# A change to a kernel

A Trainium2 kernel in raw Bass. Each change is traced through the code before it is run; then its result is given, and at the end why.

## The inputs

From the reference program:

~~~python
D_MODEL = 1024
BATCH = 1
SEQ = 256
DEPTH = 2
CHUNK = 64
Q_BLOCK = 128
P_DIM = 256
MLA_HEADS = 8
MLA_NOPE = 64
MLA_ROPE = 32
MLA_V = 64
Q_LORA = 256
KV_LORA = 256
ROPE_BASE = 10000.0
SB_HEADS = 8
SB_DIM = 64
FOX_HEADS = 16
FOX_DIM = 64
D_FF = ((-(-8 * D_MODEL // 3)) + 255) // 256 * 256
DEEPNORM_ALPHA = (2.0 * DEPTH) ** 0.25
DEEPNORM_BETA = (8.0 * DEPTH) ** -0.25
N_EVEN = (DEPTH + 1) // 2
N_ODD = DEPTH // 2
IN_A = Q_LORA + KV_LORA + MLA_ROPE
IN_B = 3 * SB_HEADS * SB_DIM
IN_C = 3 * FOX_HEADS * FOX_DIM + FOX_HEADS
MIX_A = MLA_HEADS * MLA_V + SB_HEADS * SB_DIM
MIX_C = FOX_HEADS * FOX_DIM
DEPTH_2 = 1
D_MIX = D_MODEL
RET_HEADS = 4
RET_DK = 128
RET_DV = 128
RET_CHUNK = 128
NSA_HEADS = 8
NSA_KV_GROUPS = 2
NSA_HPG = NSA_HEADS // NSA_KV_GROUPS
NSA_DH = 64
CMP_LEN = 32
CMP_STRIDE = 16
CMP_HID = 256
SEL_BLOCK = 64
SEL_TOPN = 16
WINDOW = 512
FORCED_SCORE = 1e9
ROPE_THETA = 10000.0
PEER_HEADS = 8
PEER_NKEYS = 128
PEER_TOPK = 16
PEER_DQ = 256
def setup_inputs(seed=0):
    out = dict(first_inputs(seed))
    for name, value in second_inputs(seed + 1).items():
        if name != "x":
            out[name + "_2"] = value
    return out
def setup_inputs(seed=0):
    import zlib
    import numpy as np
    out = dict(_drawn_inputs(seed))
    spreads = {}
    factors = {'a_q_norm': 8.0,
     'a_kv_norm': 8.0,
     'ple_b_gate': 8.0,
     'b_ada_2': 3.448,
     'g_norm_mix_2': 8.0,
     'pe_cmp_k_2': 8.0,
     'pe_cmp_v_2': 8.0,
     'w_cmp_k1_2': 3.569,
     'b_cmp_k1_2': 8.0,
     'w_cmp_k2_2': 3.546,
     'b_cmp_v1_2': 40.966,
     'g_norm_ffn_2': 7.647,
     'g_norm_final_2': 7.789}
    for name, (base, spread) in spreads.items():
        noise = np.random.default_rng([zlib.crc32(name.encode()), seed]).standard_normal(out[name].shape)
        drawn = base * np.exp(spread * noise) if base else spread * noise
        out[name] = __import__('jax').numpy.asarray(drawn.astype(out[name].dtype))
    for name, factor in factors.items():
        out[name] = (out[name] * factor).astype(out[name].dtype)
    return out
~~~

## The kernel

This version passes the check below. Parts that the changes do not touch are left out, as marked.

~~~python
from contextlib import ExitStack
import numpy as np
import concourse.bass as bass
from concourse import mybir
F32 = mybir.dt.float32
F32R = mybir.dt.float32r
U32 = mybir.dt.uint32
ALU = mybir.AluOpType
ACT = mybir.ActivationFunctionType
AX = mybir.AxisListType
ENG = mybir.EngineType
P = 128
S = 256
NT = S // P
D = 1024
KD = D // P
HALF = 512
F = 2816
KF = F // P
ALPHA = 4.0 ** 0.25
# ... lines 21 to 26 left out
RH, RDK = 4, 128
NCB = (S - 32) // 16 + 1
CMPH = 256
NE = 128
PH = 8
TOPK = 16
LEAD = 32
RING = 3
AHEAD = 3
BODY = 2 * RING
# ... lines 37 to 39 left out
KEEP = {}
# ... lines 41 to 57 left out
class Lane:
    def __init__(self, nc, engine, name):
        self.e, self.sem, self.n, self.seen = engine, nc.alloc_semaphore(f"{name}_done"), 0, {}
    def did(self, instruction):
        instruction.then_inc(self.sem, 1)
        self.n += 1
        return (self.sem, self.n)
    def wait(self, *results):
        for r in results:
            if r is None:
                continue
            sem, value = r
            if self.seen.get(id(sem), 0) < value:
                self.e.wait_ge(sem, value)
                self.seen[id(sem)] = value
def build(nc, a, out, dbg=None):
# ... lines 74 to 76 left out
    T, C, V, G = pe.e, act.e, dve.e, pool.e
# ... lines 78 to 84 left out
    def sb(stack, name, shape, dt=F32):
        return stack.enter_context(nc.sbuf_tensor(name, shape, dt))
    def load(engine, dst, src, name):
        sem = nc.alloc_semaphore(f"ld_{name}")
        engine.dma_start(dst, src).then_inc(sem, 16)
        return (sem, 16)
    bank = [base.enter_context(nc.psum_tensor(f"bank{i}", [P, HALF], F32))[:, :] for i in range(8)]
# ... lines 92 to 99 left out
    mod = sb(base, "mod", [P, 6 * KD])
    ga2 = sb(base, "ga2", [P, D])
    gains = sb(base, "gains", [P, 2 * KD])
    nhalf = sb(base, "nhalf", [P, 4])
    ident = keep[:, slice(*KEEP["ident"])]
    iota = keep[:, slice(*KEEP["iota"])]
    ones = keep[:, slice(*KEEP["ones"])]
    def vcol(name, k=0, n=1):
        return vec[:, VEC[name][0] + k:VEC[name][0] + k + n]
    stream = a["stream"]
    pieces = stream.shape[0]
    landed = [nc.alloc_semaphore(f"piece_landed{i}") for i in range(RING)]
    s_high = nc.alloc_semaphore("piece_high")
    s_low = nc.alloc_semaphore("piece_low")
    s_used = nc.alloc_semaphore("piece_used")
    def load_piece(slot, q):
        src = stream[bass.ds(q, 1)].rearrange("a p n -> (a p) n")
        sp.dma_start(ring[slot][:, :], src).then_inc(landed[slot], 16)
# ... lines 118 to 129 left out
    def split(q, i=None, low=V):
        s, rounds = (0, 0) if i is None else (i * BODY, i * (BODY // RING))
# ... lines 132 to 135 left out
        C.activation(wh[q % AHEAD][:, :], ring[slot][:, :], ACT.Copy).then_inc(s_high, 1)
        low.wait_ge(s_high, s + (q + 1))
        low.tensor_tensor(wl[q % AHEAD][:, :], ring[slot][:, :], wh[q % AHEAD][:, :],
                          ALU.subtract).then_inc(s_low, 1)
    def piece_ops(q, s, products):
        T.wait_ge(s_low, s + (q + 1))
        products(wh[q % AHEAD], wl[q % AHEAD]).then_inc(s_used, 1)
    def step(products, low=V):
        q = pos["q"]
        piece_ops(q, 0, products)
        if q + AHEAD < pieces:
            split(q + AHEAD, low=low)
        pos["q"] = q + 1
        ada_step()
        return (s_used, q + 1)
    def mm3(o, left, right, start, stop):
        T.matmul(o, left[0], right[0], start=start, stop=False, skip_group_check=True)
        T.matmul(o, left[0], right[1], start=False, stop=False, skip_group_check=True)
        return T.matmul(o, left[1], right[0], start=False, stop=stop, skip_group_check=True)
    operand = {"ready": []}
# ... lines 156 to 162 stand in the diff
                for kk in range(min(per, nk - k0)):
# ... lines 164 to 169 stand in the diff
                                   (h[:, kk * width:(kk + 1) * width], l[:, kk * width:(kk + 1) * width]),
                                   k == 0, k == nk - 1)
                return last
            done = step(products)
        return done
    def feature_piece(dst, low=V):
        def products(h, l):
            for k in range(KD):
                need_x(k)
                last = mm3(dst, (h[:, k * P:(k + 1) * P], l[:, k * P:(k + 1) * P]),
                           (xh[:, k, :], xl[:, k, :]), k == 0, k == KD - 1)
            return last
        return step(products, low)
    ada = {"next": None, "turn": 0, "every": 2}
    def ada_step():
        n = ada["next"]
        ada["turn"] += 1
        if n is None or n > 6 * KD or not ada["every"] or ada["turn"] % ada["every"]:
            return
        if n < 6 * KD:
            act.wait(ada["done"][n - 2] if n >= 2 else None)
            C.dma_start(ada["tile"][n % 2][:, :], a["w_ada"][n]).then_inc(ada["sem"][n % 2], 16)
        if n >= 1:
            m = n - 1
            t = ada["tile"][m % 2]
            dve.wait((ada["sem"][m % 2], 16 * (m // 2 + 1)), ada["cond"])
            ada["done"].append(dve.did(V.tensor_tensor_reduce(
                out=t[:, :], in0=t[:, :], in1=ada["silu_c"][:, :], scale=1.0, scalar=0.0,
                op0=ALU.mult, op1=ALU.add, accum_out=mod[:, m:m + 1])))
        ada["next"] = n + 1
    def turn(src, dst_banks, ready):
        out = []
        for j in range(KD // 2):
            pe.wait(*ready[j])
            for kk in range(2):
                for t in range(NT):
                    k = 2 * j + kk
                    last = T.transpose(dst_banks[j][:, kk * S + t * P:kk * S + (t + 1) * P],
                                       src[:, t, k * P:(k + 1) * P], ident)
            out.append(pe.did(last))
        return out
    def split_banks(banks, turned, gain=None, bias=None, tmp=None):
        operand["ready"] = []
        highs = []
        for j in range(len(banks) + 1):
            if j < len(banks):
                if gain is None:
                    act.wait(turned[j])
                    src = banks[j][:, :].rearrange("p (a t) -> p a t", a=2)
                else:
# ... lines 220 to 223 left out
                    g = act.did(C.activation(tmp[:, k + 1, :], banks[j][:, S:2 * S], ACT.Identity, bias=bias(k + 1),
                                             scale=gain(k + 1)))
                    act.wait(g)
                    src = tmp[:, k:k + 2, :]
                highs.append((act.did(C.activation(xh[:, 2 * j:2 * j + 2, :], src, ACT.Copy)), src))
            if j > 0:
                i = j - 1
                hi, src = highs[i]
                dve.wait(hi)
                operand["ready"].append(dve.did(V.tensor_tensor(xl[:, 2 * i:2 * i + 2, :], src, xh[:, 2 * i:2 * i + 2, :],
                                                                ALU.subtract)))
# ... lines 235 to 242 left out
    def residual_and_stats(z, st, g, y, scale, banks):
        dve.wait(y)
        gs = slice(g * HALF, (g + 1) * HALF)
        for t in range(NT):
            m = dve.did(V.scalar_tensor_tensor(z[:, t, gs], x[:, t, gs], scale, banks[t][:, :], ALU.mult, ALU.add))
        dve.wait(m)
        for t in range(NT):
            s = dve.did(V.bn_stats(st[:, t, g, :], z[:, t, gs]))
        return s
# ... lines 252 to 278 left out
    def rope(dst, src, cos, sin, h, d, scope_tiles, ready, free=None):
# ... lines 280 to 286 left out
        dve.wait(*ready, free)
# ... lines 288 to 304 left out
    def deliver(j, b, done):
        src = b[:, :].rearrange("p (a t) -> p a t", a=2)
        act.wait(done)
        hi = act.did(C.activation(xh[:, 2 * j:2 * j + 2, :], src, ACT.Copy))
        dve.wait(hi)
        operand["ready"][j] = dve.did(V.tensor_tensor(xl[:, 2 * j:2 * j + 2, :], src, xh[:, 2 * j:2 * j + 2, :],
                                                      ALU.subtract))
    def softmax_heads(units, mask, scale, base, ready, before=(), own_banks=True):
        n = name("sm")
        scope = ExitStack()
# ... lines 315 to 318 left out
        sums = sb(scope, f"{n}_sum", [P, len(units), NT])
        rec = sb(scope, f"{n}_rec", [P, len(units), NT])
        masked, expd, normed, turned, moved, valued = {}, {}, {}, {}, {}, {}
        pe.wait(*ready)
        act.wait(*before)
        for st in range(len(units) + 4):
            ada_step()
            u = st
            if u < len(units):
# ... lines 328 to 347 left out
                expd[u] = act.did(C.activation(pr[u % 4][:, P:384], sc[u % 3][:, P:384], ACT.Exp,
                                               bias=nm[:, u, 1:2], accum_out=sums[:, u, 1:2]))
# ... lines 350 to 378 left out
            if 0 <= u < len(units):
# ... lines 380 to 382 left out
                if h % 4 == 0 and first and h >= 8:
                    pe.wait(operand["ready"][base // 2 + h // 4 - 2])
# ... lines 385 to 389 left out
    def pair_turn(dst, src, ready, banks, scale=1.0):
        done = {}
        for j in range(len(src) // 2):
            b = banks[j % len(banks)]
            pe.wait(*ready, done.get(j - len(banks)))
# ... lines 395 to 401 left out
            done[j] = act.did(C.activation(dst[0:rows, 2 * j:2 * j + 2, :],
                                           b[0:rows, :].rearrange("p (a t) -> p a t", a=2), ACT.Copy,
                                           scale=scale))
# ... lines 405 to 413 left out
    ada["sem"] = [nc.alloc_semaphore(f"ada_landed{i}") for i in range(2)]
# ... lines 415 to 424 left out
        operand["ready"].append(dve.did(V.tensor_tensor(xl[:, js, :], xt_f[:, js, :], xh[:, js, :], ALU.subtract)))
# ... lines 426 to 429 left out
    def load_behind(used, dst, src, nm_):
        G.wait_ge(s_used, used)
# ... lines 432 to 435 left out
    def debug(nm_, ap, ready):
        if dbg is not None and nm_ in dbg:
            sem = nc.alloc_semaphore(f"dbg_{nm_}")
            pool.wait(*ready)
            G.dma_start(dbg[nm_], ap).then_inc(sem, 16)
            for lane in lanes:
                lane.wait((sem, 16))
    def mixer_a():
        scope = ExitStack()
# ... lines 445 to 450 left out
        outer2, scope = scope, ExitStack()
# ... lines 452 to 487 left out
        for dst, b in ((sbq, bank[4:6]), (sbk, bank[6:8]), (sbv, bank[4:6])):
# ... lines 489 to 494 left out
            if dst is sbq:
# ... lines 496 to 505 left out
                for k in range(4):
                    dve.wait(turned[k // 2])
                    g = dve.did(V.tensor_scalar(cT[:, k, :], bank[k // 2][:, (k % 2) * S:(k % 2 + 1) * S],
                                                vcol("qkv_norm", k), None, ALU.mult))
                act.wait(g)
                h = act.did(C.activation(ch[:, :, :], cT[:, :, :], ACT.Copy))
                dve.wait(h)
                lo = dve.did(V.tensor_tensor(cl[:, :, :], cT[:, :, :], ch[:, :, :], ALU.subtract))
# ... lines 514 to 523 left out
        for t in range(NT):
            kc = pool.did(G.tensor_copy(ka[:, t, :, NOPE:QKD], kr_t[:, t:t + 1, :].broadcast_to([P, NH, ROPE])))
        pe.wait(lo)
        y = project((ch[:, 0:2, :], cl[:, 0:2, :]), 2, bank[0:2])
        act.wait(y)
        for t in range(NT):
            qn = act.did(C.activation(qa[:, t, :, 0:NOPE], bank[t][:, :].rearrange("p (h d) -> p h d", h=NH), ACT.Copy))
        pe.wait(sb_done)
        y = project((ch[:, 0:2, :], cl[:, 0:2, :]), 2, [bank[4][:, 0:256], bank[5][:, 0:256]], 256)
# ... lines 533 to 536 left out
        y = project((ch[:, 2:4, :], cl[:, 2:4, :]), 2, bank[6:8])
        act.wait(y)
        for t in range(NT):
            kn = act.did(C.activation(ka[:, t, :, 0:NOPE], bank[6 + t][:, :].rearrange("p (h d) -> p h d", h=NH), ACT.Copy))
        pe.wait(qn)
        y = project((ch[:, 2:4, :], cl[:, 2:4, :]), 2, bank[0:2])
        act.wait(y)
        for t in range(NT):
            vn = act.did(C.activation(va[:, t, :], bank[t][:, :], ACT.Copy))
        barrier()
        q1 = pair_turn(qT, [lambda t, h=h: qa[:, t, h, :] for h in range(NH)], [], bank[0:2])
        k1 = pair_turn(kT, [lambda t, h=h: ka[:, t, h, :] for h in range(NH)], [], bank[2:4])
        q2 = pair_turn(sqT, [lambda t, m=m: sbq[:, t, m * P:(m + 1) * P] for m in range(4)], [], bank[4:6], DH ** -0.5)
        k2 = pair_turn(skT, [lambda t, m=m: sbk[:, t, m * P:(m + 1) * P] for m in range(4)], [], bank[6:8])
        barrier()
# ... lines 552 to 558 stand in the diff
        softmax_heads([(h, qT[0:QKD, h, :], kT[0:QKD, h, :], [va[:, s, h * DH:(h + 1) * DH] for s in range(2)],
                        None, None, True, True) for h in range(NH)], cst("chunked"), QKD ** -0.5, 0, [q1, k1])
        az = sb(scope, "sb_a", [P, NH, 384])
        lz = sb(scope, "sb_l", [P, NH, 384])
        wz = [sb(scope, f"sb_w{i}", [P, 384]) for i in range(2)]
        spz, cum, left, valued, ex, ln = {}, {}, {}, {}, {}, {}
        pe.wait((act.sem, act.n), (dve.sem, dve.n), (pool.sem, pool.n))
        for h in range(NH):
            b = bank[h]
            rs = slice((h % 2) * DH, (h % 2) * DH + DH)
# ... lines 569 to 573 left out
            ab = act.did(C.activation(az[:, h, :], b[:, 0:384], ACT.Abs))
            act.wait(ab)
            ex[h] = act.did(C.activation(lz[:, h, :], az[:, h, :], ACT.Exp, scale=-1.0))
        for h0 in range(0, NH, 2):
            act.wait(ex[h0 + 1])
            ln[h0] = ln[h0 + 1] = act.did(C.activation(lz[:, h0:h0 + 2, :], lz[:, h0:h0 + 2, :], ACT.Ln, bias=1.0))
        for st in range(NH + 1):
            h = st
            if h < NH:
                dve.wait(ln[h])
                s1 = dve.did(V.scalar_tensor_tensor(az[:, h, :], bank[h][:, 0:384], 0.0, lz[:, h, :], ALU.max, ALU.add))
# ... lines 585 to 591 left out
            h = st - 1
            if h >= 0:
                dve.wait(cum[h])
                left[h] = dve.did(V.scalar_tensor_tensor(az[:, h, :], bank[h][:, 0:384], 0.0, cst("past_add"),
                                                         ALU.min, ALU.add))
                act.wait(left[h], valued.get(h - 2))
# ... lines 598 to 607 left out
        scope = ExitStack()
# ... lines 609 to 657 left out
    def ffn(z, st, scope, layer, before):
        hh = sb(scope, f"h_high{layer}", [P, KF, S], F32R)
        hl = sb(scope, f"h_low{layer}", [P, KF, S], F32R)
        sg = [sb(scope, f"silu{layer}_{i}", [P, S]) for i in range(3)]
        hf = [sb(scope, f"h_full{layer}_{i}", [P, S]) for i in range(3)]
        s_silu = nc.alloc_semaphore(f"silu_done{layer}")
        s_gate = nc.alloc_semaphore(f"gate_steps{layer}")
        q0 = pos["q"]
        def tile(u, i):
            n3 = 0 if i is None else i * 3
            s = 0 if i is None else i * BODY
            q = q0 + 2 * u
            ga, gb = bank[u % 3], bank[3 + u % 3]
            for piece, g in ((0, ga), (1, gb)):
                if piece == 0:
                    if i is not None or u >= 3:
                        T.wait_ge(s_gate, 3 * n3 + 3 * (u - 3) + 1 if i is not None else 3 * (u - 3) + 1)
                def products(h, l, g=g):
                    for k in range(KD):
                        if i is None:
                            need_x(k)
                        last = mm3(g[:, 0:S], (h[:, k * P:(k + 1) * P], l[:, k * P:(k + 1) * P]),
                                   (xh[:, k, :], xl[:, k, :]), k == 0, k == KD - 1)
                    return last
                piece_ops(q + piece, s, products)
                split(q + piece + AHEAD, i)
                if piece == 0:
                    C.wait_ge(s_used, s + (q + 1))
                    if i is not None or u >= 3:
                        C.wait_ge(s_gate, 3 * n3 + 3 * (u - 3) + 1)
# ... lines 688 to 694 left out
            V.tensor_tensor(hf[u % 3][:, :], sg[u % 3][:, :], gb[:, 0:S], ALU.mult).then_inc(s_gate, 1)
            V.wait_ge(s_gate, 3 * n3 + (3 * u + 1))
            row = u if i is None else bass.ds(n3 + u, 1)
            hrow = hh[:, row, :] if i is None else hh[:, row, :].rearrange("p a t -> p (a t)")
            lrow = hl[:, row, :] if i is None else hl[:, row, :].rearrange("p a t -> p (a t)")
            V.tensor_copy(hrow, hf[u % 3][:, :]).then_inc(s_gate, 1)
            V.wait_ge(s_gate, 3 * n3 + (3 * u + 2))
            V.tensor_tensor(lrow, hf[u % 3][:, :], hrow, ALU.subtract).then_inc(s_gate, 1)
        for u in range(3):
            tile(u, None)
        with nc.Fori(1, KF // 3, engines=(ENG.PE, ENG.Activation, ENG.DVE)) as i:
            for u in range(3):
                tile(u, i)
        for u in range(3 * (KF // 3), KF):
# ... lines 709 to 726 stand in the diff
        pll = sb(scope, f"p_l{layer}", [P, 2, S], F32R)
        pool.wait((dve.sem, dve.n), (act.sem, act.n), (pe.sem, pe.n))
        return pf, phh, pll, load(G, pf[:, :, :], a["p_fm"][layer], f"p{layer}")
    def ple(scope, layer, last_layer, loaded, x_done):
        pf, phh, pll, ld = loaded
        u = sb(scope, f"ple_u{layer}", [P, NT, D])
        act.wait(ld)
        h = act.did(C.activation(phh[:, :, :], pf[:, :, :], ACT.Copy))
        dve.wait(h)
        p_ready = dve.did(V.tensor_tensor(pll[:, :, :], pf[:, :, :], phh[:, :, :], ALU.subtract))
        sig = {}
        for g in range(2):
            y = project((xh, xl), KD, bank[2 * g:2 * g + 2])
            gs = slice(g * HALF, (g + 1) * HALF)
            for t in range(NT):
                dve.wait(y)
                b = dve.did(V.tensor_tensor(u[:, t, gs], bank[2 * g + t][:, :], rows[:, 4, gs], ALU.add))
                act.wait(b)
                sig[t, g] = act.did(C.activation(u[:, t, gs], u[:, t, gs], ACT.Sigmoid))
        pe.wait(p_ready)
        done = []
        for g in range(2):
            y = project((phh, pll), 2, bank[4 + 2 * g:6 + 2 * g])
            gs = slice(g * HALF, (g + 1) * HALF)
            for t in range(NT):
                dve.wait(y, sig[t, g], x_done)
                m = dve.did(V.tensor_tensor(u[:, t, gs], u[:, t, gs], bank[4 + 2 * g + t][:, :], ALU.mult))
                dve.wait(m)
                done.append(dve.did(V.tensor_tensor(x[:, t, gs], x[:, t, gs], u[:, t, gs], ALU.add)))
        if not last_layer:
            turned = turn(x, bank[0:4], [done[0:2], done[0:2], done[2:4], done[2:4]])
            done = [split_banks(bank[0:4], turned)]
        return done
    ada["next"] = None
    for layer, mixer in ((0, mixer_a), (1, mixer_c)):
        if layer == 1:
            pool.wait((dve.sem, dve.n))
            later["rows"] = load(G, rows[:, :, :], a["rows1"].unsqueeze(0).broadcast_to([P, 5, D]), "rows1")
        if layer == 1:
            ada["every"] = 2
        scope = ExitStack()
        mixer()
        ada["every"] = 0 if layer == 0 else 2
        z = sb(scope, f"z_mix{layer}", [P, NT, D])
        st = sb(scope, f"stats_mix{layer}", [P, NT, 2, 6])
        dve.wait(ld_x)
        for g in range(2):
            y = project((xh, xl), KD, bank[2 * g:2 * g + 2])
            sd = residual_and_stats(z, st, g, y, ALPHA, bank[2 * g:2 * g + 2])
        pool.wait(later["rows"])
        dve.wait(later["rows"])
        lo, xd = layer_norm_into_x(z, st, sd, f"ln1_g{layer}", f"ln1_b{layer}", (rows[:, 0, :], rows[:, 1, :]), scope)
        debug(f"ln1_{layer}", x[:, :, :], [xd])
        scope.close()
        ada["every"] = 2
        scope = ExitStack()
        z = sb(scope, f"z{layer}", [P, NT, D])
        st = sb(scope, f"stats{layer}", [P, NT, 2, 6])
        ple_operand = ple_load(scope, layer)
# ... lines 786 to 806 stand in the diff
        sq = sb(scope, f"{n}_sq", [P, NT, D])
        ss = sb(scope, f"{n}_ss", [P, NT])
        sv = sb(scope, f"{n}_sv", [P, NT])
        rr = sb(scope, f"{n}_rr", [P, NT])
        tmp = sb(scope, f"{n}_tmp", [P, KD, S])
# ... lines 812 to 814 left out
        s2 = dve.did(V.tensor_tensor_reduce(out=sq[:, 1, :], in0=x[:, 1, :], in1=x[:, 1, :], scale=1.0, scalar=0.0,
                                            op0=ALU.mult, op1=ALU.add, accum_out=ss[:, 1:2]))
        dve.wait(s, s2)
        e = dve.did(V.tensor_scalar(sv[:, :], ss[:, :], 1.0 / D, 1e-6, ALU.mult, ALU.add))
# ... lines 819 to 821 left out
        normed = [act.did(C.activation(sq[:, 0, :], x[:, 0, :], ACT.Copy, scale=rr[:, 0:1])),
# ... lines 823 to 825 left out
        return split_banks(banks, turned, lambda k: gains[:, which * KD + k:which * KD + k + 1],
                           lambda k: mod[:, shift + k:shift + k + 1], tmp)
    def row_of(row, dg, col):
        for k in range(KD):
            d_ = dve.did(V.tensor_scalar(dg[:, k, :], ident, mod[:, col + k:col + k + 1], None, ALU.mult))
        pe.wait(d_, (act.sem, act.n))
        for g in range(2):
            last = T.matmul(bank[6 + g][:, :], ones, dg[:, 4 * g:4 * g + 4, :].rearrange("p k n -> p (k n)"),
                            start=True, stop=True)
        b = pe.did(last)
        act.wait(b)
        for g in range(2):
            c = act.did(C.activation(row[:, g * HALF:(g + 1) * HALF], bank[6 + g][:, :], ACT.Copy))
        return row, c
    scope = ExitStack()
    rms_operand(scope, 0, [(dve.sem, dve.n)], bank[4:8])
    release()
    scope.close()
# ... lines 844 to 850 stand in the diff
    rk = sb(inner, "rk", [P, NT, HALF])
    rv = sb(inner, "rv", [P, NT, HALF])
    rg = sb(inner, "rg", [P, NT, HALF])
    nq = sb(inner, "nq", [P, NT, HALF])
    kdup = {n: sb(inner, f"kdup_{n}", [P, NT, 2, 2, DH]) for n in ("kc", "vc", "ks", "kw")}
# ... lines 856 to 862 left out
    freed = {}
    rotated = {}
    rd = None
    for n, (dst, kind) in enumerate(((rq, "r"), (rk, "r"), (rv, None), (rg, "silu"), (nq, "n"))):
        b = bank[2 * (n % 3):2 * (n % 3) + 2]
# ... lines 868 to 874 stand in the diff
                rd, freed[n] = rope(dst[:, t, :].rearrange("p (h d) -> p h d", h=h),
                                    b[t][:, :].rearrange("p (h d) -> p h d", h=h),
                                    tab(f"cos_{kind}", t, d), tab(f"sin_{kind}", t, d), h, d, rtab, [y], rd)
                rotated[n] = rd
            else:
                act.wait(y)
                freed[n] = act.did(C.activation(dst[:, t, :], b[t][:, :], ACT.Silu if kind else ACT.Copy))
    b = bank[4:6]
    pe.wait(freed[2])
    y = project((xh, xl), KD, b)
    for t in range(NT):
# ... lines 886 to 889 left out
        for dup in range(2):
            C.activation(kdup["vc"][:, t, :, dup, :], b[t][:, 256:384].rearrange("p (g d) -> p g d", g=2), ACT.Copy)
        vdone = act.did(C.activation(nvs[:, t, :], b[t][:, 384:512], ACT.Copy))
    b = [bank[0][:, 0:256], bank[1][:, 0:256]]
    pe.wait(freed[3])
    y = project((xh, xl), KD, b, 256)
    for t in range(NT):
# ... lines 897 to 899 left out
        act.wait(freed[6])
        vdone = act.did(C.activation(nvw[:, t, :], b[t][:, 128:256], ACT.Copy))
    pool.wait(rd)
    for i, n in enumerate(("kc", "ks", "kw")):
        for t in range(NT):
# ... lines 905 to 911 stand in the diff
    rqT = sb(inner, "rqT", [P, RH, S])
    rkT = sb(inner, "rkT", [P, RH, S])
    nqT = sb(inner, "nqT", [P, NH // 2, S])
    kT = {n: sb(inner, f"kT_{n}", [P, 2, S]) for n in kdup}
    pt1 = pair_turn(rqT, [lambda t, m=m: rq[:, t, m * P:(m + 1) * P] for m in range(4)], [rotated[0], freed[4]], bank[2:4])
    pt2 = pair_turn(rkT, [lambda t, m=m: rk[:, t, m * P:(m + 1) * P] for m in range(4)], [rotated[1], vdone], bank[4:6])
# ... lines 918 to 920 left out
        last = T.transpose(bank[7][:, t * 32:t * 32 + 3 * NH], gt_f[:, t * P:(t + 1) * P], ident[0:3 * NH, 0:3 * NH])
    td = pe.did(last)
    act.wait(td)
    for t in range(NT):
        gd = act.did(C.activation(gt[:, t, :].rearrange("p (b h) -> p b h", b=3),
                                  bank[7][:, t * 32:t * 32 + 3 * NH].rearrange("p (h b) -> p b h", b=3), ACT.Copy))
    for n, b in zip(("vc", "kc", "ks", "kw"), (bank[0], bank[1], bank[4], bank[5])):
        kTd = pair_turn(kT[n], [lambda t, g=g, n=n: kdup[n][:, t, g, :, :].rearrange("p a d -> p (a d)") for g in range(2)],
                        [vdone, freed[6], pt2] if n == "vc" else [kd], [b])
# ... lines 930 to 932 left out
    def retention_values():
        for h in range(RH):
            pe.wait(taken[h])
            done = pe.did(values(bank[5:7], h * RDK, RDK, att[h], [rv[:, s_, h * RDK:(h + 1) * RDK] for s_ in range(2)]))
# ... lines 937 to 942 left out
        dve.wait(done)
# ... lines 944 to 951 left out
        e = dve.did(V.tensor_scalar(rvr[:, :], rmv[:, :, :, 1].rearrange("p t h -> p (t h)"), 1e-6, None, ALU.add))
# ... lines 953 to 1013 left out
    for n, bias in (("vc", "b_cmp_v"), ("kc", "b_cmp_k")):
        pe.wait(wins_done[n])
        hidden = bank[7 if n == "vc" else 0]
        for k0 in range(0, 16, 4):
            def products(h, l, k0=k0, n=n, hidden=hidden):
                for kk in range(4):
                    k = k0 + kk
                    cs = slice(kk * CMPH, (kk + 1) * CMPH)
                    last = mm3(hidden[0:2 * NCB, 0:CMPH], (whole[n][:, k, :, :].rearrange("p g c -> p (g c)"),
                                                            whole_l[n][:, k, :, :].rearrange("p g c -> p (g c)")),
                               (h[:, cs], l[:, cs]), k == 0, k == 15)
                return last
# ... lines 1026 to 1037 left out
        for m in range(2):
            src = bank[7][:, S + m * 32:S + m * 32 + 2 * NCB].rearrange("p (g c) -> p g c", g=2)
# ... lines 1040 to 1079 left out
    pe.wait(*operand["ready"][0:2], kcd, vcd)
# ... lines 1081 to 1109 left out
    dve.wait(m, gd)
# ... lines 1111 to 1113 left out
    for t in range(NT):
        d_ = dve.did(V.tensor_tensor(pc_[:, t, :, :], pc_[:, t, :, :], csm[:, t, :].unsqueeze(2).broadcast_to([P, NH, 32]),
# ... lines 1116 to 1123 left out
    p2 = act.did(C.activation(pcT[:, :, :], bank[2][:, :].rearrange("p (a t) -> p a t", a=2), ACT.Copy))
# ... lines 1125 to 1131 left out
    for h in range(NH):
        rows_ = slice((h % 2) * DH, (h % 2 + 1) * DH)
# ... lines 1134 to 1139 left out
    for g in range(2):
        gs = slice(g * HALF, (g + 1) * HALF)
        y = project((xh, xl), KD, bank[2 * g:2 * g + 2])
        for t in range(NT):
            dve.wait(y, ga1_done)
            d_ = dve.did(V.tensor_tensor(mix[:, t, gs], bank[2 * g + t][:, :], ga1[:, gs], ALU.mult))
            dve.wait(d_)
            xd = dve.did(V.tensor_tensor(x[:, t, gs], x[:, t, gs], mix[:, t, gs], ALU.add))
    release()
# ... lines 1149 to 1155 stand in the diff
    early.close()
    peer = ExitStack()
    WA = sb(peer, "weighted", [P, NE, S])
    iT = sb(peer, "route_i", [P, S])
    jT = sb(peer, "route_j", [P, S])
    wT = sb(peer, "route_w", [P, S])
    spare = WA[:, LEAD:NE, :].rearrange("p j t -> p (j t)")
# ... lines 1163 to 1173 left out
    keys = carve(2 * PH, NE)
    ld_keys = load(G, keys, a["subkeys"], "subkeys")
    qp = [carve(S) for i in range(2)]
    sc1 = [carve(NT, NE) for i in range(2)]
    sc2 = [carve(NE) for i in range(2)]
# ... lines 1179 to 1183 left out
    for st in range(2 * PH + 1):
        ph = st
        if ph < 2 * PH:
            b = bank[ph % 2]
            pe.wait(moved.get(ph - 2))
            if ph == 0:
                G.wait_ge(s_low, pos["q"] + AHEAD)
            y = feature_piece(b[:, 0:S], low=G)
            act.wait(y, scored.get(ph - 2))
            moved[ph] = act.did(C.activation(qp[ph % 2], b[:, 0:S], ACT.Copy))
        ph = st - 1
# ... lines 1195 to 1203 left out
        copied[ph] = act.did(C.activation(sc1[ph % 2], b2[:, 0:S].rearrange("p (t n) -> p t n", t=NT), ACT.Copy))
# ... lines 1205 to 1216 left out
    s_gelu = nc.alloc_semaphore("gelu_done")
    q0 = pos["q"]
    pe.wait(*copied.values())
    def down(q, s, u, n, first=False):
        if not first:
            T.wait_ge(s_gelu, n + (u - 2))
        def products(h, l):
            for k in range(KD):
                last = mm3(bank[4 + u % 3][:, 0:S], (h[:, k * P:(k + 1) * P], l[:, k * P:(k + 1) * P]),
                           (xh[:, k, :], xl[:, k, :]), k == 0, k == KD - 1)
            return last
        piece_ops(q, s, products)
    def lead_tile(u, i):
        n = 0 if i is None else i * BODY
        down(q0 + u, n, u, n, first=i is None and u < 3)
        split(q0 + u + AHEAD, i, low=G)
        C.wait_ge(s_used, n + (q0 + u + 1))
        row = WA[:, u, :] if i is None else WA[:, bass.ds(n + u, 1), :].rearrange("p a t -> p (a t)")
        C.activation(row, bank[4 + u % 3][:, 0:S], ACT.Gelu_apprx_tanh).then_inc(s_gelu, 1)
    for u in range(BODY):
        lead_tile(u, None)
# ... lines 1238 to 1245 stand in the diff
    TV = carve(NT, PH, TOPK)
    TJ = carve(NT, PH, TOPK, dt=U32)
    AB = carve(2, NT, PH, TOPK, dt=U32)
    ABf = carve(2, NT, PH, TOPK)
    IJ = carve(2, NT, PH, TOPK)
    Wt = carve(NT, PH, TOPK)
# ... lines 1252 to 1255 left out
    for t in range(NT):
        v0 = V16[:, t, 0:2 * PH:2, :].unsqueeze(3).broadcast_to([P, PH, TOPK, TOPK])
        v1 = V16[:, t, 1:2 * PH:2, :].unsqueeze(2).broadcast_to([P, PH, TOPK, TOPK])
        dve.wait((dve.sem, dve.n))
        m = dve.did(V.tensor_tensor(c4, v0, v1, ALU.add))
# ... lines 1261 to 1271 left out
    for t in range(NT):
        s1 = dve.did(V.tensor_tensor(Wt[:, t, :, :], TV[:, t, :, :], TV[:, t, :, 0:1].broadcast_to([P, PH, TOPK]),
                                     ALU.subtract))
    act.wait(s1)
    e_ = act.did(C.activation(Wt, Wt, ACT.Exp))
# ... lines 1277 to 1281 left out
    io16 = iota[:, 0:TOPK].unsqueeze(1).broadcast_to([P, PH * TOPK, TOPK])
    c3 = cand.rearrange("p h (a b) -> p (h a) b", a=TOPK)
    for w in range(2):
        for t in range(NT):
            pos_ = ABf[:, w, t, :, :].rearrange("p h k -> p (h k)").unsqueeze(2).broadcast_to([P, PH * TOPK, TOPK])
            idx_ = I16f[:, t, w:2 * PH:2, :].unsqueeze(2).broadcast_to([P, PH, TOPK, TOPK])
            dve.wait((dve.sem, dve.n))
            m = dve.did(V.tensor_tensor(c3, pos_, io16, ALU.is_equal))
# ... lines 1290 to 1292 left out
            picked = dve.did(V.tensor_reduce(IJ[:, w, t, :, :], c4, AX.X, ALU.add))
    dve.wait(e_)
    m = dve.did(V.tensor_reduce(wsum, Wt, AX.X, ALU.add))
    dve.wait(m)
    m = dve.did(V.reciprocal(wsum, wsum))
    dve.wait(m)
# ... lines 1299 to 1311 stand in the diff
    scope = ExitStack()
# ... lines 1313 to 1321 stand in the diff
    dve.wait(rdone)
    V.wait_ge(s_gelu, LEAD)
# ... lines 1324 to 1329 stand in the diff
        toks = slice(tok, tok + TB) if i is None else bass.ds(tok, TB)
# ... lines 1331 to 1348 stand in the diff
            last = T.matmul(b[:, k * P:(k + 1) * P], o_i[:, k, :], o_j[:, k, :], start=True, stop=True,
                            skip_group_check=True)
        last.then_inc(s_wp, 1)
    def copy_group(u, i):
        n = 0 if i is None else i * GROUPS
        tok = TB * u if i is None else i * (GROUPS * TB) + TB * u
        toks = slice(tok, tok + TB) if i is None else bass.ds(tok, TB)
        by_tile = bank[u % GROUPS][:, :].rearrange("p (t j) -> p j t", t=TB)
        C.wait_ge(s_wp, n + (u + 1))
        C.activation(WA[:, LEAD:NE, toks], by_tile[:, LEAD:NE, :], ACT.Copy).then_inc(s_wc, 1)
    def multiply_lead(u, i):
        n = 0 if i is None else i * GROUPS
        tok = TB * u if i is None else i * (GROUPS * TB) + TB * u
        dst = WA[:, 0:LEAD, slice(tok, tok + TB) if i is None else bass.ds(tok, TB)]
        V.wait_ge(s_wc, n + (u + 1))
        V.tensor_tensor(dst, dst, bank[u % GROUPS][:, :].rearrange("p (t j) -> p j t", t=TB)[:, 0:LEAD, :],
                        ALU.mult).then_inc(s_wm, 1)
    for u in range(GROUPS):
# ... lines 1367 to 1371 left out
    with nc.Fori(1, S // TB // GROUPS, engines=(ENG.PE, ENG.Activation, ENG.DVE, ENG.Pool)) as i:
        for u in range(GROUPS):
# ... lines 1374 to 1376 left out
    copy_group(S // TB - 1, None)
    for u in (S // TB - 2, S // TB - 1):
        multiply_lead(u, None)
    for lane in lanes:
        lane.wait((s_wc, S // TB), (s_wm, S // TB))
    scope.close()
    scope = ExitStack()
# ... lines 1384 to 1386 left out
    s_weighed = nc.alloc_semaphore("tile_weighed")
    s_parts = nc.alloc_semaphore("weighted_parts")
    def tile_row(j, n):
        return WA[:, j, :] if isinstance(n, int) else WA[:, bass.ds(n + j, 1), :].rearrange("p a t -> p (a t)")
# ... lines 1391 to 1398 left out
    def parts(u, n, used, s):
# ... lines 1400 to 1403 left out
        V.tensor_tensor(wal[u % 3][:, :], tile_row(u, n), wah[u % 3][:, :], ALU.subtract).then_inc(s_parts, 1)
    def up(q, s, u, n):
        T.wait_ge(s_parts, n * 2 + (2 * u + 2))
        plain = isinstance(n, int)
        def products(h, l):
            for t in range(NT):
                ts = slice(t * P, (t + 1) * P)
                for g in range(2):
                    gs = slice(g * HALF, (g + 1) * HALF)
                    last = mm3(bank[2 * g + t][:, :], (wah[u % 3][:, ts], wal[u % 3][:, ts]), (h[:, gs], l[:, gs]),
                               plain and u == 0, plain and u == NE - 1)
            return last
# ... lines 1416 to 1445 left out
    V.wait_ge(s_weighed, NE - LEAD)
# ... lines 1447 to 1454 left out
    G.wait_ge(s_low, pieces - RING + 1)
# ... lines 1456 to 1461 left out
    scope = ExitStack()
# ... lines 1463 to 1467 left out
    for t in range(NT):
        for g in range(2):
            gs = slice(g * HALF, (g + 1) * HALF)
            dve.wait(ga2_done)
# ... lines 1472 to 1480 left out
    s_out = nc.alloc_semaphore("out_written")
# ... lines 1482 to 1487 left out
def constants():
# ... lines 1489 to 1519 left out
    keep = np.concatenate([np.eye(P), np.broadcast_to(idx[None, :], (P, P)), np.ones((P, P))], 1).astype(np.float32)
    return keep, early
def two_tiles(w):
    k, n = w.shape
    return w.reshape(k // 256, 2, P, n // HALF, HALF).transpose(3, 0, 2, 1, 4).reshape(-1, P, PIECE)
def four_tiles(w):
    return w.reshape(-1, 4, P, 256).transpose(0, 2, 1, 3).reshape(-1, P, PIECE)
def eight_tiles(w):
    w = np.pad(w, ((0, 0), (0, -w.shape[1] % P)))
    return w.reshape(KD, P, -1, P).transpose(2, 1, 0, 3).reshape(-1, P, PIECE)
def one_tile(w):
    return w.reshape(-1, P, PIECE)
def between(a, b):
    return np.stack([a, b], 1).reshape(-1, P, PIECE)
def layouts(i):
    g = {k: np.asarray(v) for k, v in i.items()}
    a_in, c_in, w2_in = g["a_w_in"][0], g["c_w_in"][0], g["w_in_2"][0]
    uq = g["a_w_uq"][0].reshape(256, NH, QKD)
# ... lines 1538 to 1544 stand in the diff
    up = g["peer_up_2"][0].reshape(NE, NE, D).transpose(1, 0, 2)
    experts = np.concatenate([down[:LEAD], between(down[LEAD:], up[:NE - LEAD]), up[NE - LEAD:]])
    seq = [two_tiles(a_in[:, :512]), eight_tiles(a_in[:, 512:544]), two_tiles(a_in[:, 544:]),
           two_tiles(uq[:, :, :NOPE].reshape(256, 512)), uq_rope,
           two_tiles(ukv[:, :, :NOPE].reshape(256, 512)), two_tiles(ukv[:, :, NOPE:].reshape(256, 512)),
           two_tiles(g["a_w_out"][0]), *ffn(0),
           eight_tiles(c_in[:, 3072:]), two_tiles(c_in[:, :3072]), two_tiles(g["c_w_out"][0]), *ffn(1),
           two_tiles(w2_in[:, :2560]), two_tiles(kv[:, [0, 2, 1, 3]].reshape(D, 512)),
           four_tiles(kv[:, [4, 5]].reshape(D, 256)), eight_tiles(w2_in[:, 3328:]),
           four_tiles(g["w_cmp_v1_2"][0]), four_tiles(g["w_cmp_k1_2"][0]), two_tiles(g["w_out_2"][0]),
           eight_tiles(g["w_peer_q_2"][0]), experts]
# ... lines 1556 to 1560 left out
    vec = {"qkv_norm": np.concatenate([col(g["a_q_norm"][0]), col(g["a_kv_norm"][0])], 1),
           "g_mix": col(g["g_norm_mix_2"][0]), "g_ffn": col(g["g_norm_ffn_2"][0]), "b_ada": col(g["b_ada_2"][0]),
# ... lines 1563 to 1571 left out
    return {
# ... lines 1573 to 1579 left out
        "subkeys": g["peer_subkeys_2"][0].reshape(2 * PH, NE, P).transpose(2, 0, 1),
# ... lines 1581 to 1592 left out
~~~

## The check

Each version is built for the chip and then run in the instruction-level simulator with its race detector on. The run must end, and the outputs must be finite and agree with the reference within bounds. A version can fail by a data race, a semaphore race, a deadlock, NaN or inf, wrong values, a read of memory that it has not written, or a refusal by the build. The simulator fills memory that was never written with NaN and refuses most reads of bytes that still belong to an earlier tile.

## Change 1, to the kernel above

~~~diff
--- before.py
+++ after.py
@@ -156,7 +156,7 @@
     def need_x(k):
         if operand["ready"]:
             pe.wait(operand["ready"][k // 2])
-    def project(left, nk, dst, width=HALF):
+    def project(left, nk, dst, width=HALF, need=None):
         per = PIECE // width
         for k0 in range(0, nk, per):
             def products(h, l, k0=k0):
@@ -164,6 +164,8 @@
                     k = k0 + kk
                     if left[0] is xh:
                         need_x(k)
+                    if need:
+                        need(k)
                     for t in range(NT):
                         ts = slice(t * P, (t + 1) * P)
                         last = mm3(dst[t], (left[0][:, k, ts], left[1][:, k, ts]),
@@ -552,7 +554,7 @@
         scope.close()
         scope = ExitStack()
         ada["next"] = 0
-        ada["every"] = 1
+        ada["every"] = 2
         act.wait(later["c"])
         ada["cond"] = act.did(C.activation(ada["silu_c"][:, :], ada["silu_c"][:, :], ACT.Silu))
         new_operand()
@@ -709,18 +711,11 @@
             tile(u, None)
         pos["q"] = q0 + 2 * KF
         sums = [bank[6], bank[7], bank[1], bank[4]]
-        for k in range(KF):
-            def products(h, l, k=k):
-                pe.wait((s_gate, 3 * max(k + 1, KF - 2)))
-                for t in range(NT):
-                    ts = slice(t * P, (t + 1) * P)
-                    for g in range(2):
-                        gs = slice(g * HALF, (g + 1) * HALF)
-                        last = mm3(sums[2 * g + t][:, :], (hh[:, k, ts], hl[:, k, ts]), (h[:, gs], l[:, gs]),
-                                   k == 0, k == KF - 1)
-                return last
-            y = step(products)
-        return [residual_and_stats(z, st, g, y, ALPHA, sums[2 * g:2 * g + 2]) for g in range(2)][1]
+        for g in range(2):
+            y = project((hh, hl), KF, sums[2 * g:2 * g + 2],
+                        need=lambda k: pe.wait((s_gate, 3 * max(k + 1, KF - 2))))
+            done = residual_and_stats(z, st, g, y, ALPHA, sums[2 * g:2 * g + 2])
+        return done
     def ple_load(scope, layer):
         pf = sb(scope, f"p_f{layer}", [P, 2, S])
         phh = sb(scope, f"p_h{layer}", [P, 2, S], F32R)
@@ -786,21 +781,23 @@
         sd = ffn(z, st, scope, layer, xd)
         lo, xd = layer_norm_into_x(z, st, sd, f"ln2_g{layer}", f"ln2_b{layer}", (rows[:, 2, :], rows[:, 3, :]), scope)
         debug(f"ln2_{layer}", x[:, :, :], [xd])
+        if layer == 1:
+            ada["every"] = 1
+            while ada["next"] <= 6 * KD:
+                ada_step()
+            mb = dve.did(V.tensor_tensor(mod[:, :], mod[:, :], vcol("b_ada", 0, 6 * KD), ALU.add))
+            dve.wait(mb)
+            V.scalar_tensor_tensor(gains[:, 0:KD], mod[:, KD:2 * KD], 1.0, vcol("g_mix", 0, KD), ALU.add, ALU.mult)
+            gd = dve.did(V.scalar_tensor_tensor(gains[:, KD:2 * KD], mod[:, 4 * KD:5 * KD], 1.0, vcol("g_ffn", 0, KD),
+                                                ALU.add, ALU.mult))
+            dve.wait(gd)
         ada["every"] = 0
         done = ple(scope, layer, layer == 1, ple_operand, xd)
         release()
         debug(f"ple_{layer}", x[:, :, :], done)
         scope.close()
-    while ada["next"] <= 6 * KD:
-        ada_step()
     barrier()
     layers.close()
-    mb = dve.did(V.tensor_tensor(mod[:, :], mod[:, :], vcol("b_ada", 0, 6 * KD), ALU.add))
-    dve.wait(mb)
-    V.scalar_tensor_tensor(gains[:, 0:KD], mod[:, KD:2 * KD], 1.0, vcol("g_mix", 0, KD), ALU.add, ALU.mult)
-    gd = dve.did(V.scalar_tensor_tensor(gains[:, KD:2 * KD], mod[:, 4 * KD:5 * KD], 1.0, vcol("g_ffn", 0, KD),
-                                        ALU.add, ALU.mult))
-    dve.wait(gd)
     debug("mod", mod[:, :], [gd])
     def rms_operand(scope, which, x_done, banks):
         n = name("rms")
@@ -844,7 +841,7 @@
     scope = ExitStack()
     mix = sb(scope, "mix2", [P, NT, D])
     ga1_row = sb(scope, "ga1", [P, D])
-    ga1_diag = sb(scope, "ga1_diag", [P, KD, P])
+    row_diag = sb(scope, "row_diag", [P, KD, P])
     inner = ExitStack()
     rtab = [sb(inner, f"rope_n{i}", [P, HALF]) for i in range(2)]
     rq = sb(inner, "rq", [P, NT, HALF])
@@ -868,7 +865,9 @@
         pe.wait(freed.get(n - 3))
         y = project((xh, xl), KD, b)
         if n == 0:
-            ga1, ga1_done = row_of(ga1_row, ga1_diag, 2 * KD)
+            ga1, ga1_done = row_of(ga1_row, row_diag, 2 * KD)
+            dve.wait(ga1_done)
+            ga2, ga2_done = row_of(ga2, row_diag, 5 * KD)
         for t in range(NT):
             if kind in ("r", "n"):
                 h, d = (RH, RDK) if kind == "r" else (NH, DH)
@@ -905,7 +904,7 @@
             for dup in range(2):
                 kd = pool.did(G.tensor_copy(kdup[n][:, t, :, dup, :],
                                             krot[:, t, i, :].rearrange("p (g d) -> p g d", g=2)))
-    pe.wait(vdone)
+    pe.wait(ga2_done)
     y = feature_piece(bank[7][:, 0:S])
     act.wait(y)
     s = act.did(C.activation(gt_f[:, :], bank[7][0:3 * NH, 0:S], ACT.Sigmoid))
@@ -1149,7 +1148,6 @@
     debug("x2", x[:, :, :], [xd])
     scope.close()
     scope = ExitStack()
-    ga2, ga2_done = row_of(ga2, sb(scope, "ga2_diag", [P, KD, P]), 5 * KD)
     rms_operand(scope, 1, [xd], bank[4:8])
     release()
     scope.close()
@@ -1238,8 +1236,6 @@
     with nc.Fori(1, LEAD // BODY, engines=(ENG.PE, ENG.Activation, ENG.Pool)) as i:
         for u in range(BODY):
             lead_tile(u, i)
-    for u in range(LEAD - LEAD % BODY, LEAD):
-        lead_tile(u, None)
     q1 = q0 + LEAD
     cand = carve(PH, TOPK * TOPK)
     cand2 = carve(PH, TOPK * TOPK)
@@ -1299,13 +1295,18 @@
     for t in range(NT):
         wd = dve.did(V.tensor_tensor(Wt[:, t, :, :], Wt[:, t, :, :], wsum[:, t, :].unsqueeze(2).broadcast_to([P, PH, TOPK]),
                                      ALU.mult))
-    for n_, (src, ready) in enumerate(((IJ[:, 0], picked), (IJ[:, 1], picked), (Wt, wd))):
+    def turn_route(n_, src, ready, dst):
         pe.wait(ready)
         for t in range(NT):
             last = T.transpose(bank[1 + n_][:, t * P:(t + 1) * P], src[:, t, :, :].rearrange("p h k -> p (h k)"), ident)
         r_ = pe.did(last)
         act.wait(r_)
-        rdone = act.did(C.activation((iT, jT, wT)[n_][:, :], bank[1 + n_][:, 0:S], ACT.Copy))
+        return act.did(C.activation(dst[:, :], bank[1 + n_][:, 0:S], ACT.Copy))
+    turn_route(0, IJ[:, 0], picked, iT)
+    turn_route(1, IJ[:, 1], picked, jT)
+    for u in range(LEAD - LEAD % BODY, LEAD):
+        lead_tile(u, None)
+    rdone = turn_route(2, Wt, wd, wT)
     debug("iT", iT[:, :], [rdone])
     debug("jT", jT[:, :], [rdone])
     debug("wT", wT[:, :], [rdone])
@@ -1313,9 +1314,11 @@
     TB = 4
     oh_i = [sb(scope, f"onehot_i{i}", [P, TB, NE]) for i in range(2)]
     oh_j = [sb(scope, f"onehot_j{i}", [P, TB, NE]) for i in range(2)]
+    s_oe = nc.alloc_semaphore("onehot_i_plain")
     s_oi = nc.alloc_semaphore("onehot_i_done")
+    s_oj = nc.alloc_semaphore("onehot_j_done")
     s_dj = nc.alloc_semaphore("iota_minus_j")
-    s_oj = nc.alloc_semaphore("onehot_j_steps")
+    s_aj = nc.alloc_semaphore("onehot_j_steps")
     s_wp = nc.alloc_semaphore("route_product")
     s_wc = nc.alloc_semaphore("route_copied")
     s_wm = nc.alloc_semaphore("route_multiplied")
@@ -1324,6 +1327,7 @@
     pool.wait(rdone)
     GROUPS = 4
     def route_group(u, i):
+        r = 0 if i is None else i
         n = 0 if i is None else i * GROUPS
         tok = TB * u if i is None else i * (GROUPS * TB) + TB * u
         o_i, o_j, b = oh_i[u % 2], oh_j[u % 2], bank[u % GROUPS]
@@ -1331,18 +1335,25 @@
         if i is not None or u >= 2:
             V.wait_ge(s_wp, n + (u - 1))
             G.wait_ge(s_wp, n + (u - 1))
-        for k in range(TB):
-            one = slice(tok + k, tok + k + 1) if i is None else bass.ds(tok + k, 1)
-            last = V.tensor_scalar(o_i[:, k, :], iota, iT[:, one], wT[:, one], ALU.is_equal, ALU.mult)
-        last.then_inc(s_oi, 1)
-        G.tensor_tensor(o_j[:, :, :], iota.unsqueeze(1).broadcast_to([P, TB, NE]),
-                        jT[:, toks].unsqueeze(2).broadcast_to([P, TB, NE]), ALU.subtract).then_inc(s_dj, 1)
-        C.wait_ge(s_dj, n + (u + 1))
-        C.activation(o_j[:, :, :], o_j[:, :, :], ACT.Abs).then_inc(s_oj, 1)
-        C.wait_ge(s_oj, n * 2 + (2 * u + 1))
-        C.activation(o_j[:, :, :], o_j[:, :, :], ACT.Relu, scale=-1.0, bias=1.0).then_inc(s_oj, 1)
+        def over_rows(t_):
+            return t_[:, toks].unsqueeze(2).broadcast_to([P, TB, NE])
+        iota_b = iota.unsqueeze(1).broadcast_to([P, TB, NE])
+        V.tensor_tensor(o_i[:, :, :], iota_b, over_rows(iT), ALU.is_equal).then_inc(s_oe, 1)
+        G.wait_ge(s_oe, n + (u + 1))
+        G.tensor_tensor(o_i[:, :, :], o_i[:, :, :], over_rows(wT), ALU.mult).then_inc(s_oi, 1)
+        if u == GROUPS - 1:
+            G.tensor_tensor(o_j[:, :, :], iota_b, over_rows(jT), ALU.subtract).then_inc(s_dj, 1)
+            C.wait_ge(s_dj, r + 1)
+            C.activation(o_j[:, :, :], o_j[:, :, :], ACT.Abs).then_inc(s_aj, 1)
+            C.wait_ge(s_aj, r * 2 + 1)
+            C.activation(o_j[:, :, :], o_j[:, :, :], ACT.Relu, scale=-1.0, bias=1.0).then_inc(s_aj, 1)
+        else:
+            V.tensor_tensor(o_j[:, :, :], iota_b, over_rows(jT), ALU.is_equal).then_inc(s_oj, 1)
         T.wait_ge(s_oi, n + (u + 1))
-        T.wait_ge(s_oj, n * 2 + (2 * u + 2))
+        if u == GROUPS - 1:
+            T.wait_ge(s_aj, r * 2 + 2)
+        else:
+            T.wait_ge(s_oj, r * (GROUPS - 1) + (u + 1))
         if i is not None:
             T.wait_ge(s_wm, n + (u - GROUPS + 1))
         for k in range(TB):
@@ -1538,7 +1549,7 @@
     ukv = g["a_w_ukv"][0].reshape(256, NH, 128)
     uq_rope = np.pad(uq[:, :, NOPE:].reshape(2, P, 256).transpose(1, 0, 2).reshape(1, P, HALF), ((0, 0), (0, 0), (0, HALF)))
     def ffn(l):
-        return [between(eight_tiles(g["ffn_w1"][l]), eight_tiles(g["ffn_w3"][l])), one_tile(g["ffn_w2"][l]),
+        return [between(eight_tiles(g["ffn_w1"][l]), eight_tiles(g["ffn_w3"][l])), two_tiles(g["ffn_w2"][l]),
                 two_tiles(g["ple_w_gate"][l]), two_tiles(g["ple_w_proj"][l])]
     kv = w2_in[:, 2560:3328].reshape(D, 6, P)
     down = g["peer_down_2"][0].reshape(NE, NE, KD, P).transpose(1, 3, 2, 0).reshape(NE, P, PIECE)
~~~

### Trace

1. Hunks in order.
- `project` gains `need=None`, called as `need(k)`.
- `mixer_a` sets `ada["every"]` to 2 instead of 1.
- `ffn`'s second product runs as two `project` calls over banks 6, 7 and then 1, 4.
- Layer 1 finishes `mod` and `gains` before `ple`, and the old block after `barrier()` is removed.
- `ga1_diag` becomes `row_diag`. `ga2` is built right after `ga1` through banks 6 and 7, and the later `ga2_diag` build is gone.
- `pe.wait(vdone)` before the bank 7 piece becomes `pe.wait(ga2_done)`.
- Lead tiles 30 and 31 move between the second and third route transposes.
- Route one-hots are redistributed over DVE, Pool and ACT, with new `s_oe` and `s_aj` and a changed `s_oj`.
- `ffn_w2` is laid out by `two_tiles`.

2. `ffn_w2` layout. The weight is 2816 x 1024. `two_tiles` reshapes it to (11, 2, 128, 2, 512) and transposes it to (2, 11, 128, 2, 512). That gives 22 pieces, g outermost, each holding k = 2j and 2j+1. `project` with nk = 22 and per = 1024/512 = 2 makes 11 steps for each g, 22 in all, which equals the old KF pieces. Slices `kk * width` pick the matching k tile, so contents and total agree.

3. Are banks 1 and 4 free for g = 1, and 6 and 7 for g = 0? Tile u uses banks u%3 and 3+u%3, so 1 and 4 were last used by u = 19. The first `need(0)` waits for 3*max(1, 20) = 60, which means tiles 0 to 19 are complete, silu and product reads included. k = 20 waits for 63 and k = 21 for 66, so the last `hh`/`hl` rows are written before they are read. For g = 1 the lane has already seen 66. Banks 6 and 7 are outside the tile set. `residual_and_stats` of g = 0 reads 6 and 7 while PE writes 1 and 4, which are different banks. It waits for y = `(s_used, q+1)`. DVE's splits for the next three pieces stand earlier in its queue, so PE is not starved by that wait. The `hh` operand is not `xh`, so `need_x` is skipped correctly.

4. Ada: is the read of `mod` ordered after its last writer? The new block puts `V.tensor_tensor(mod...)` straight after `while ada["next"] <= 6 * KD: ada_step()`. If that loop emits anything, its last `tensor_tensor_reduce` writes `mod` column 47 and the next DVE instruction reads it with no wait. The Trainium skill's VectorE page says the drain does not make a same-engine read-after-write safe. So it matters whether the loop runs.

5. Count of active calls; 49 are needed (n = 0 to 48).
- Layer 0: softmax over 8 units makes 12 calls, 6 active. The out projection runs with every = 0. The w2 product makes 22 steps, 11 active. Total 17.
- Layer 1, every = 2: input pieces 1 + 24 = 25. Softmax over 16 fox heads (the code has `h >= 8`) makes 20 calls. The out projection makes 8. That is 53 calls; the softmax runs with every = 1, so 13 of the input calls and 19 of the softmax's are active, total 49.
- w2 makes 22 calls, none active. The 49th arrives at call 19 of the softmax's 20.

So the `while` loop emits nothing. The last reduction lies before g = 1's `residual_and_stats`, whose `dve.wait(m)` names a later count on the same lane, and the layer norm adds more. The mixer_c body is left out; the count rests on its pieces, its head number and its `ada["every"]`. The margin is about sixteen active calls.

6. Rest of that block. `dve.wait(mb)` precedes the `gains` writes, and `dve.wait(gd)` follows. The two writes touch columns 0:8 and 8:16. `mod` and `gains` live in `base`, so `layers.close()` does not free them. ACT reads them in `rms_operand` after the `barrier()`. Later `step` calls return at `n > 6 * KD`, so no later reduction overwrites `mod`. `gd` is still bound for `debug`.

7. Row build. The first `row_of` reads `row_diag` on PE, then ACT copies banks 6 and 7. `dve.wait(ga1_done)` then holds DVE's rewrite of `row_diag` until ACT has copied, hence until PE has finished reading it. The second matmuls wait for `(act.sem, act.n)`, which covers the bank reads. DVE waits on ACT, ACT on PE, and PE only on earlier DVE and ACT work, so no cycle forms. `ga2` is a `base` tile, and `ga2_done` is still bound at its later reader.

8. Lost `pe.wait(vdone)`. Loop projections use banks 0 to 5, the kv pieces 4, 5, 0 and 1, so bank 7's last reader is the `ga2` copy, covered by `ga2_done`. `pt1` writes banks 2 and 3 under `freed[4]`. `pt2` writes 4 and 5 and lists `vdone` itself. The `vc` turn on bank 0 lists `vdone` and `freed[6]`, and bank 1 follows it on PE. Nothing printed leaned on the removed wait.

9. Removed `ga2` build before `rms_operand(scope, 1, ...)`. Its scratch overlays `mix` and `ga1`, whose last reader is the DVE chain ending in `xd`, passed as `x_done`. Space falls by one 4 KiB tile.

10. Lead tail. LEAD = 32 and BODY = 6, so the loop ends at tile 29 and tiles 30 and 31 remain. They use banks 4 and 5; route transposes use 1, 2 and 3. Waits are s_gelu 28 and 29, already reachable. Their rows are WA 30 and 31, outside `spare`, which starts at row 32. Splits of pieces q0+33 and q0+34 still precede the expert stage on ACT and Pool. `V.wait_ge(s_gelu, LEAD)` stands after them in code, and ACT reaches both gelus without needing DVE beyond `picked`. `rdone` is a later ACT count than the iT and jT copies, so it covers all three.

11. Route counts. Round r, n = 4r. `s_oe` and `s_oi` rise once a group: r = 0, u = 0 waits for 1; r = 7, u = 2 waits for 31; r = 15, u = 3 waits for 64. `s_oj` rises three times a round: waits 1, 2, 3, then 4, 5, 6; r = 15, u = 2 waits for 48. `s_dj` rises once: r+1, last 16. `s_aj` rises twice: 2r+1 and 2r+2, last 32. Each semaphore has one incrementing engine.

12. Buffer reuse. Group g writes `oh_*[g%2]` after `s_wp` >= g-1, meaning product g-2 is complete, and both V and G carry that wait before their writes. Pool's in-place multiply waits for `s_oe`, and PE waits for `s_oi`. At u = 3 Pool writes `o_j`, ACT waits for `s_dj`, then for its own first step, then PE waits for the second. `multiply_lead` still waits for `s_wc`, so PE's `s_wm` wait covers the ACT bank read too. The exact interleaving lines are left out, but V, G and ACT need only products of older groups.

13. Legality and values. All new operands are fp32 SBUF tiles; Pool touches no PSUM. `is_equal` in `tensor_tensor` already appears for `c3`. Equality times weight equals the old fused form, and 1 - |d| clipped at 0 is the same one-hot for integers.

14. Weighing. No certain fault was found. The riskiest new access is the DVE read of `mod` before `ple`; it is closed by ada finishing inside layer 1's mixer, followed by `dve.wait(m)` in `residual_and_stats`. If hidden lines cut the ada calls, a data race would come first. The forecast is a pass.

Verdict before the run: it passes the check (chance of passing: 83 in 100).

### Result

The version passed the check.

## Why change 1 passed

A near version failed with a semaphore race:

~~~text
SemaphoreRace: Activation (I-9238) waits for semaphore $134 onehot_j_steps >= 10, which can be met by DVE (I-9220) (incremented it to 9), Pool (I-9236) (incremented it to 10) and also by DVE (I-9220) (incremented it to 9), DVE (I-9292) (incremented it to 13): on hardware the wait may pass after either.
~~~

From that version to this one:

~~~diff
--- before.py
+++ after.py
@@ -1317,5 +1317,7 @@
     s_oe = nc.alloc_semaphore("onehot_i_plain")
     s_oi = nc.alloc_semaphore("onehot_i_done")
-    s_oj = nc.alloc_semaphore("onehot_j_steps")
+    s_oj = nc.alloc_semaphore("onehot_j_done")
+    s_dj = nc.alloc_semaphore("iota_minus_j")
+    s_aj = nc.alloc_semaphore("onehot_j_steps")
     s_wp = nc.alloc_semaphore("route_product")
     s_wc = nc.alloc_semaphore("route_copied")
@@ -1326,4 +1328,5 @@
     GROUPS = 4
     def route_group(u, i):
+        r = 0 if i is None else i
         n = 0 if i is None else i * GROUPS
         tok = TB * u if i is None else i * (GROUPS * TB) + TB * u
@@ -1340,13 +1343,16 @@
         G.tensor_tensor(o_i[:, :, :], o_i[:, :, :], over_rows(wT), ALU.mult).then_inc(s_oi, 1)
         if u == GROUPS - 1:
-            G.tensor_tensor(o_j[:, :, :], iota_b, over_rows(jT), ALU.subtract).then_inc(s_oj, 1)
-            C.wait_ge(s_oj, n * 3 + (3 * u + 1))
-            C.activation(o_j[:, :, :], o_j[:, :, :], ACT.Abs).then_inc(s_oj, 1)
-            C.wait_ge(s_oj, n * 3 + (3 * u + 2))
-            C.activation(o_j[:, :, :], o_j[:, :, :], ACT.Relu, scale=-1.0, bias=1.0).then_inc(s_oj, 1)
+            G.tensor_tensor(o_j[:, :, :], iota_b, over_rows(jT), ALU.subtract).then_inc(s_dj, 1)
+            C.wait_ge(s_dj, r + 1)
+            C.activation(o_j[:, :, :], o_j[:, :, :], ACT.Abs).then_inc(s_aj, 1)
+            C.wait_ge(s_aj, r * 2 + 1)
+            C.activation(o_j[:, :, :], o_j[:, :, :], ACT.Relu, scale=-1.0, bias=1.0).then_inc(s_aj, 1)
         else:
-            V.tensor_tensor(o_j[:, :, :], iota_b, over_rows(jT), ALU.is_equal).then_inc(s_oj, 3)
+            V.tensor_tensor(o_j[:, :, :], iota_b, over_rows(jT), ALU.is_equal).then_inc(s_oj, 1)
         T.wait_ge(s_oi, n + (u + 1))
-        T.wait_ge(s_oj, n * 3 + (3 * u + 3))
+        if u == GROUPS - 1:
+            T.wait_ge(s_aj, r * 2 + 2)
+        else:
+            T.wait_ge(s_oj, r * (GROUPS - 1) + (u + 1))
         if i is not None:
             T.wait_ge(s_wm, n + (u - GROUPS + 1))
~~~

The easiest place to break was the split of the `o_j` one-hot over three engines. In the near version DVE (`.then_inc(s_oj, 3)`), Pool and ACT all raised `s_oj`. Group u = 3 of the first round waits for 3*3+1 = 10, meant to be met by Pool's subtract after DVE's 9.

DVE's next group (n = 4, u = 0) has only one wait of its own, `V.wait_ge(s_wp, n + (u - 1))`, that is 3, so for the products of groups 0 to 2. Group 3's product is not needed. Its increment of 3 can therefore come before Pool's: 9 to 12 also meets 10. The message lists it as I-9292, which reached 13 in the simulated order after Pool's 10. By the code, ACT's `Abs` could then start before the subtract has written `o_j` (not run).

Now `C.wait_ge(s_dj, r + 1)` counts only Pool's subtracts, and `s_aj` only ACT's two steps. `T.wait_ge(s_oj, r * (GROUPS - 1) + (u + 1))` counts only DVE's three per round. DVE running ahead can no longer meet a wait meant for Pool's or ACT's work. The race that the message reports is of this kind: an increment that the wait did not count can meet it, and is ordered neither after the wait nor after the increments that the wait counted.

On a chip. No chip run of this version is shown, and a pass in the simulator leaves that open.

The trace in hindsight. Step 11 decided it: "Each semaphore has one incrementing engine". Recounted over 16 rounds, its finals hold: `s_oe` and `s_oi` 64, `s_oj` 48, `s_dj` 16, `s_aj` 32. It did not say why sharing would fail, namely that DVE may enter group 4 before group 3's product. Step 14 ranked the `mod` read as riskiest instead. Step 5 rests partly on the left-out `mixer_c` body; its 17 and 49 recount correctly. The pass settles for the simulator that this read is ordered, though not the exact margin. Step 12 leaned on the left-out interleaving of groups, which the pass also settles in the simulator.

To carry over. When work on one buffer is divided among engines inside a pipelined loop, check for each wait whether an engine allowed to run a group ahead can raise the same semaphore to that value in place of the intended producer. Separate counters per engine, with the per-round counts recomputed, closed it here.
